# Transformer layer: adaptive norm, windowed and dilated attention, gMLP, feed-forward

A Trainium2 kernel in Tile, and a series of changes to it. Each change is traced through the code, then its result is given.

The kernel runs one layer over three groups of 512 token columns: groups 0 and 1 are the prompt, group 2 the sample. Each fp32 operand of the large products is split into a high and a low float32r part, and the TensorEngine sums the cross products in PSUM. The softmax and value products of a head slot are written as a generator in `self.back` (its scores are written by `flush`), and `tick` writes a few of its steps after each projection tile, so softmax and value products overlap later projections; `weave` alternates two generators. All SBUF and PSUM tiles come from tags with a fixed number of slots, such as two for "rs", "tb", "pp" and "acc" and five for "sc", and the framework orders engines and DMAs by the tiles they touch. A slot passes on when every access to its earlier tile is done, so the order in which the generators are written decides which tile waits for which.

## The inputs

The reference program's inputs, by name, type and shape:

~~~text
x_prompt: float32 [1, 1024, 1024]
x_sample: float32 [1, 512, 1024]
c_prompt: float32 [1, 1024]
c_sample: float32 [1, 1024]
w_ada: float32 [1, 1024, 6144]
b_ada: float32 [1, 6144]
g_pre_mix: float32 [1, 1024]
w_in: float32 [1, 1024, 2816]
w_s: float32 [1, 4, 128, 128]
b_s: float32 [1, 4, 128]
g_gmlp: float32 [1, 256]
w_out: float32 [1, 1024, 1024]
g_post_mix: float32 [1, 1024]
g_pre_ffn: float32 [1, 1024]
w_gu: float32 [1, 1024, 5632]
w_down: float32 [1, 2816, 1024]
g_post_ffn: float32 [1, 1024]
~~~

## The kernel

This version passes the check below.

~~~python
import math
from contextlib import ExitStack
import numpy as np
import concourse.bass as bass
import concourse.tile as tile
from concourse import bass_isa, mybir
F32 = mybir.dt.float32
F32R = mybir.dt.float32r
I32 = mybir.dt.int32
AF = mybir.ActivationFunctionType
ALU = mybir.AluOpType
AX = mybir.AxisListType
PSUM = bass.MemoryType.PSUM
DRAM = bass.MemoryType.DRAM
RED = bass_isa.ReduceOp
D = 1024
KC = 8
NG = 3
TG = 512
DFF = 2816
NJ = DFF // 128
RMS_EPS = 1e-6
LN_EPS = 1e-5
NEG = -1e30
GELU_C = math.sqrt(2.0 / math.pi)
GELU_A = 0.044715
RSQRT_MAGIC = 0x5F3759DF
def alibi(h):
    return float(np.float32(2.0) ** (np.float32(-8.0) * np.float32(h + 1) / np.float32(12)))
def distance_tables():
    k = np.arange(128)[:, None]
    out = []
    w = np.arange(256)[None, :]
    d = np.abs(w - 64 - k)
    out.append(np.where(d <= 64, -d, NEG))
    for b in (-1, 0, 1):
        n = np.arange(128)[None, :]
        d = np.abs(2 * (n - k) + b)
        out.append(np.where(d <= 64, -4 * d, NEG))
    n = np.arange(128)[None, :]
    d = np.abs(n - k)
    out.append(np.where((n - k) % 2 == 0, -8 * d, NEG))
    out.append(np.where((n - k) % 4 == 0, -4 * d, NEG))
    return np.concatenate([np.asarray(o, np.float32) for o in out], axis=1)
def v3(ap, w):
    return ap.rearrange("p (a b) -> p a b", b=w)
def weave(a, b):
    todo = [a, b]
    while todo:
        g = todo.pop(0)
        try:
            next(g)
        except StopIteration:
            continue
        todo.append(g)
        yield
class Group:
    def __init__(self, halves, st, c):
        self.halves = halves
        self.n = TG * len(halves)
        self.st = st
        self.nt = self.n // 128
        self.c = c
class Layer:
    def __init__(self, tc, ctx, a):
        self.tc = tc
        self.nc = tc.nc
        self.a = a
        self.P = Group([0, 1], 8, 0)
        self.S = Group([2], 4, 1)
        pool = lambda name, **kw: ctx.enter_context(tc.tile_pool(name=name, bufs=1, **kw))
        self.cp = pool("cp")
        self.sb = pool("sb")
        self.ps = pool("ps", space=PSUM)
        self.dr = pool("dr", space=DRAM)
        self.mix = self.dr.tile([NG, KC, 128, TG], F32, name="mix")
        self.x1 = self.dr.tile([NG, 128, KC, TG], F32, name="x1")
        self.h = {}
        self.rs2 = {}
        self.pending = []
        self.wlo = 0
        self.ready = {}
        self.ada_due = -RATE[3]
        self.back = []
        self.ada = iter(())
    BUFS = dict(wraw=4, whl=4, h=16, sc=5, qk=4, v=5, st=3, vm=2, pp=2, ta=3, tb=2, tj=1, xc=2, acc=2, rs=2, rq=4, gs=2)
    def t(self, tag, shape, dt=F32):
        return self.sb.tile(shape, dt, tag=tag, name=tag, bufs=self.BUFS[tag])
    def t4(self, tag, dt=F32):
        return self.t(tag, [128, 1024], dt)
    def t2(self, tag, dt=F32):
        return self.t(tag, [128, 512], dt)
    PBUFS = dict(mm=4, st=2, pv=2)
    def p(self, tag):
        return self.ps.tile([128, 512], F32, tag="p" + tag, name="p" + tag, bufs=self.PBUFS[tag])
    def tick(self, n):
        if n < 0:
            self.flush()
        while n and self.back:
            if next(self.back[0], self) is self:
                self.back.pop(0)
            else:
                n -= 1
    def flush(self):
        todo, self.pending = self.pending, []
        with self.tc.high_priority(offset=EARLY["s"]):
            for f in todo:
                f()
    def split(self, hi, lo, src, eng=None):
        self.nc.scalar.copy(hi, src)
        (eng or self.nc.vector).tensor_tensor(out=lo, in0=src, in1=hi.bitcast(F32), op=ALU.subtract)
    def weights(self, src, n=1024, share=0):
        ws = []
        for o in range(0, n, 512):
            e = min(512, n - o)
            w = self.t("whl", [128, 2, 512], F32R)
            raw = self.t2("wraw")
            self.nc.sync.dma_start(out=raw[:, :e], in_=src[:, o:o + e])
            self.wlo = (self.wlo + share) % 4
            eng = self.nc.gpsimd if self.wlo < share else self.nc.vector
            self.split(w[:, 0, :e], w[:, 1, :e], raw[:, :e], eng)
            ws.append(w)
        return ws
    def mm(self, out, lhsT, rhs, start, stop=True):
        self.nc.tensor.matmul(out, lhsT, rhs, start=start, stop=stop, skip_group_check=True)
    def mm3(self, out, w, kcs, hs, first=True, last=True):
        n = len(kcs)
        for i, (k, hk) in enumerate(zip(kcs, hs)):
            o = slice(128 * (k % 4), 128 * (k % 4) + 128)
            wh, wl = w[k // 4][:, 0, o], w[k // 4][:, 1, o]
            self.mm(out, wh, hk[:, 0], first and i == 0, False)
            self.mm(out, wh, hk[:, 1], False, False)
            self.mm(out, wl, hk[:, 0], False, last and i == n - 1)
    def rsqrt(self, y, v, t, ss, scale, eps):
        nc = self.nc
        nc.vector.tensor_scalar(out=v, in0=ss, scalar1=scale, scalar2=eps, op0=ALU.mult, op1=ALU.add)
        nc.vector.tensor_scalar(out=y.bitcast(I32), in0=v.bitcast(I32), scalar1=1, scalar2=None,
                                op0=ALU.arith_shift_right)
        nc.vector.tensor_scalar(out=y.bitcast(I32), in0=y.bitcast(I32), scalar1=-1, scalar2=RSQRT_MAGIC,
                                op0=ALU.mult, op1=ALU.add)
        for _ in range(3):
            nc.vector.tensor_tensor(out=t, in0=y, in1=y, op=ALU.mult)
            nc.vector.scalar_tensor_tensor(out=t, in0=v, scalar=-0.5, in1=t, op0=ALU.mult, op1=ALU.mult)
            nc.vector.scalar_tensor_tensor(out=y, in0=t, scalar=1.5, in1=y, op0=ALU.add, op1=ALU.mult)
    def square_sum(self, squares):
        nc = self.nc
        acc = self.t2("acc")
        for i, sq in enumerate(squares):
            if i == 0:
                sq(acc)
            else:
                t = self.t2("ta")
                sq(t)
                nc.vector.tensor_tensor(out=acc, in0=acc, in1=t, op=ALU.add)
        return acc
    def rms_slow(self, ss):
        self.nc.gpsimd.partition_all_reduce(ss, ss, channels=128, reduce_op=RED.add)
        y = self.t("rs", [128, 512])
        self.rsqrt(y, self.t2("tb"), self.t2("tb"), ss, 1.0 / D, RMS_EPS)
        return y
    def rms(self, ss, keep=True):
        with self.tc.high_priority(offset=EARLY["r"]):
            return self.rms_now(ss, keep)
    def rms_now(self, ss, keep):
        nc = self.nc
        n = ss.shape[-1] // 128
        ps = self.p("st")
        for i in range(n):
            self.mm(ps[:, 2 * i:2 * i + 2], ss[:, 128 * i:128 * i + 128], self.ones.broadcast_to((128, 2)), i == 0)
        y = self.t("rq", [128, 4])[:, :n]
        nc.vector.tensor_scalar(out=y, in0=ps[:, 0:2 * n:2], scalar1=1.0 / D, scalar2=RMS_EPS, op0=ALU.mult, op1=ALU.add)
        nc.gpsimd.tensor_tensor(out=y, in0=y, in1=self.half8[:, :n], op=ALU.pow)
        return self.spread(y, keep) if keep is not None else y
    def spread(self, y, keep):
        nc = self.nc
        n = y.shape[-1]
        dg = self.t2("tb")
        ps = self.p("st")
        for i in range(n):
            o = slice(128 * i, 128 * i + 128)
            nc.scalar.activation(dg[:, o], self.ident, AF.Copy, scale=y[:, i:i + 1])
            self.mm(ps[:, o], self.ones.broadcast_to((128, 128)), dg[:, o], i == 0)
        if not keep:
            return ps
        rs = self.t("rs", [128, 512])
        nc.scalar.copy(rs, ps)
        return rs
    def load_chunk(self, src, tag="xc"):
        x = self.t2(tag)
        self.nc.sync.dma_start(out=x, in_=src)
        return x
    def constants(self):
        nc, a, cp = self.nc, self.a, self.cp
        self.par = cp.tile([128, 96], F32, name="par")
        nc.sync.dma_start(out=self.par, in_=a["par"])
        self.cst = cp.tile([128, 128 + 896], F32, name="cst")
        nc.scalar.dma_start(out=self.cst[:, 0:128], in_=a["cst"][:, 0:128])
        c = self.cst
        self.ident = c[:, 0:128]
        o = 128
        self.D0, self.D1, self.D2 = c[:, o:o + 256], c[:, o + 256:o + 640], c[:, o + 640:o + 768]
        self.D2s = c[:, o + 768:o + 896]
        p = self.par
        self.gains = [p[:, 8 * i:8 * i + 8] for i in range(4)]
        self.b_ada = p[:, 32:80].rearrange("p (m k) -> p m k", k=8)
        cT = v3(p[:, 80:96], 2)
        self.mod = cp.tile([128, 6, 8, 2], F32, name="mod")
        self.G = [cp.tile([128, 8, 2], F32, name=f"G{i}") for i in range(4)]
        self.part = cp.tile([128, 8, 2], F32, name="part")
        self.sbc = cp.tile([128, 2, 512], F32, name="sbc")
        self.ones = cp.tile([128, 1], F32, name="ones")
        nc.gpsimd.memset(self.ones, 1.0)
        self.half8 = cp.tile([128, 8], F32, name="half8")
        nc.gpsimd.memset(self.half8, -0.5)
        self.sil = cp.tile([128, 8, 2], F32, name="sil")
        th = cp.tile([128, 8, 2], F32, name="th")
        nc.scalar.activation(th, cT, AF.Tanh, scale=0.5)
        nc.vector.scalar_tensor_tensor(out=th, in0=th, scalar=1.0, in1=cT, op0=ALU.add, op1=ALU.mult)
        nc.vector.tensor_scalar(out=self.sil, in0=th, scalar1=0.5, scalar2=None, op0=ALU.mult)
    def gmlp_constants(self):
        wraw = self.t2("xc")
        self.nc.sync.dma_start(out=wraw, in_=self.a["ws"])
        self.wsp = self.t("v", [128, 4, 2, 128], F32R)
        self.split(self.wsp[:, :, 0], self.wsp[:, :, 1], v3(wraw, 128))
        self.row = self.t("vm", [128, 264])
        self.nc.sync.dma_start(out=self.row, in_=self.a["row"])
    def finish_mod(self, m, ks):
        nc = self.nc
        for g in range(2):
            nc.vector.tensor_tensor(out=self.mod[:, m, ks, g], in0=self.mod[:, m, ks, g],
                                    in1=self.b_ada[:, m, ks], op=ALU.add)
            i, gain, one = {1: (0, 0, 1.0), 2: (1, 1, 0.0), 4: (2, 2, 1.0), 5: (3, 3, 0.0)}.get(m, (None,) * 3)
            if i is not None:
                nc.vector.scalar_tensor_tensor(out=self.G[i][:, ks, g], in0=self.mod[:, m, ks, g], scalar=one,
                                               in1=self.gains[gain][:, ks], op0=ALU.add, op1=ALU.mult)
    def ada_first(self):
        nc = self.nc
        z = []
        for i in range(2):
            t = self.t("v", [128, 4, 256])
            nc.vector.memset(t, 0.0)
            nc.vector.tensor_copy(t[:, :, 96:98], self.sil[:, 4 * i:4 * i + 4])
            z.append(t)
        for ch in range(4):
            ps = self.p("st")
            for pc in range(4):
                w = self.t("h", [128, 2, 4, 128])
                nc.sync.dma_start(out=w, in_=self.a["wada1"][ch, pc])
                for k2 in range(2):
                    kc = 2 * pc + k2
                    for q in range(4):
                        self.mm(ps[:, 0:128], z[kc // 4][:, kc % 4, 96 - 32 * q:224 - 32 * q], w[:, k2, q],
                                kc == 0 and q == 0, kc == 7 and q == 3)
            tr = self.t2("pp")
            nc.vector.transpose(out=tr[:, 0:128], in_=ps[:, 0:128])
            ks = slice(2 * ch, 2 * ch + 2)
            nc.vector.tensor_copy(self.mod[:, 0:2, ks, :],
                                  tr[:, 0:128].rearrange("p (m k i) -> p m k i", m=2, k=2)[:, :, :, 0:2])
            self.finish_mod(0, ks)
            self.finish_mod(1, ks)
            yield
    def ada_rest(self, ms):
        nc = self.nc
        for hf in range(2):
            for g in range(2):
                t = self.t2("tj")
                s = self.sbc[:, g]
                nc.sync.dma_start(out=s, in_=self.a["crow"][:, g, 512 * hf:512 * hf + 512])
                nc.scalar.activation(t, s, AF.Tanh, scale=0.5)
                nc.vector.scalar_tensor_tensor(out=s, in0=t, scalar=1.0, in1=s, op0=ALU.add, op1=ALU.mult)
                nc.vector.tensor_scalar(out=s, in0=s, scalar1=0.5, scalar2=None, op0=ALU.mult)
            for m in ms:
                for kc in range(8):
                    w = self.t2("wraw")
                    nc.sync.dma_start(out=w, in_=self.a["wada2"][m - 2, kc, :, 512 * hf:512 * hf + 512])
                    for g in range(2):
                        o = self.part[:, kc, g:g + 1] if hf else self.mod[:, m, kc, g:g + 1]
                        nc.vector.scalar_tensor_tensor(out=w if g else self.t2("tj"), in0=w, scalar=1.0,
                                                       in1=self.sbc[:, g], op0=ALU.mult, op1=ALU.mult, accum_out=o)
                    yield
                if hf:
                    nc.vector.tensor_tensor(out=self.mod[:, m], in0=self.mod[:, m], in1=self.part, op=ALU.add)
                    self.finish_mod(m, slice(0, 8))
    def x_stats(self, load):
        nc = self.nc
        def sq(kc):
            def f(out):
                nc.scalar.activation(out, load(kc), AF.Square)
            return f
        return self.rms(self.square_sum([sq(kc) for kc in range(KC)]))
    def x_stats_behind(self, load, rs, gi):
        nc = self.nc
        acc = self.t2("acc")
        for kc in range(KC):
            x = load(kc)
            if kc == 0:
                nc.scalar.activation(acc, x, AF.Square)
            else:
                nc.scalar.activation(x, x, AF.Square)
                nc.vector.tensor_tensor(out=acc, in0=acc, in1=x, op=ALU.add)
            yield
        rs[gi] = self.rms(acc)
    def alongside(self, g):
        self.back.insert(0, weave(self.back.pop(0), g) if self.back else g)
    def modulate(self, load, rs, G, sh, c, hs, eng):
        nc = self.nc
        eng = [nc.gpsimd if e == 'P' else nc.vector for e in eng]
        for kc in range(KC):
            x = load(kc)
            t = self.t2("tb")
            nc.vector.tensor_tensor(out=t, in0=x, in1=rs, op=ALU.mult)
            h = self.t("h", [128, 2, 512], F32R)
            nc.scalar.activation(t, t, AF.Identity, bias=sh[:, kc, c:c + 1], scale=G[:, kc, c:c + 1])
            self.split(h[:, 0], h[:, 1], t, eng[kc % len(eng)])
            hs.append(h)
            yield
    def chunks(self, src):
        return lambda kc: self.load_chunk(src[:, kc])
    def resident(self, src, tags):
        ts = []
        for i, tag in enumerate(tags):
            t = self.t(tag, [128, 2, 512])
            self.nc.sync.dma_start(out=t, in_=src[:, 2 * i:2 * i + 2])
            ts.append(t)
        return lambda kc: ts[kc // 2][:, kc % 2]
    def make_h(self, gi, rs, load, eng):
        self.h[gi] = []
        return self.modulate(load, rs, self.G[0], self.mod[:, 0], 0 if gi < 2 else 1, self.h[gi], eng)
    def project(self, grp, tiles, steps, between=None):
        ws = [self.ready.pop(ti, None) or self.weights(self.a["win"][ti], share=SHARE[grp.c]) for ti, _, _ in tiles]
        for hf, gi in enumerate(grp.halves):
            if hf and between:
                between()
            for w, (_, evac, after) in zip(ws, tiles):
                ps = self.p("mm")
                self.mm3(ps, w, range(KC), self.h[gi])
                self.flush()
                with self.tc.high_priority(offset=EARLY["e"]):
                    evac(hf, ps)
                self.tick(steps)
                if hf == len(grp.halves) - 1:
                    self.pending.append(after)
        self.more_ada(len(tiles) * RATE[grp.c])
    def more_ada(self, n):
        self.ada_due += n
        while self.ada_due >= 1:
            self.ada_due -= 1
            next(self.ada, None)
    def qk_tile(self, grp, s, g, sc):
        nc = self.nc
        n, st = grp.n, grp.st
        qhl = []
        def evac(hf, ps):
            if not qhl:
                qhl.extend(self.t4("qk", F32R) for _ in range(3))
            Q, H, L = qhl
            def dst(t, r):
                if g == 0:
                    return t[r, 512 * hf:512 * hf + 512]
                k = 512 // st
                return t[r, :n].rearrange("p (c n) -> p c n", c=st)[:, :, k * hf:k * hf + k]
            def src(r):
                return ps[r] if g == 0 else ps[r].rearrange("p (n c) -> p c n", c=st)
            lo, up = slice(0, 64), slice(64, 128)
            nc.scalar.activation(dst(Q, lo), src(lo), AF.Copy, scale=0.125)
            nc.vector.scalar_tensor_tensor(out=dst(Q, up), in0=src(lo), scalar=0.125, in1=dst(Q, lo).bitcast(F32),
                                           op0=ALU.mult, op1=ALU.subtract)
            nc.scalar.copy(dst(H, up), src(up))
            nc.vector.tensor_tensor(out=dst(L, lo), in0=src(up), in1=dst(H, up).bitcast(F32), op=ALU.subtract)
            nc.scalar.copy(dst(H, lo), src(up))
            nc.scalar.copy(dst(L, up), dst(L, lo).bitcast(F32))
        return s * 3 + g, evac, lambda: self.scores(grp, s, g, qhl, sc)
    def window(self, grp, T):
        lo, hi = 128 * T - 64, 128 * T + 192
        return max(lo, 0), min(hi, grp.n), lo
    def biased(self, out, table, slope, ps):
        self.nc.vector.scalar_tensor_tensor(out=out, in0=table, scalar=slope, in1=ps, op0=ALU.mult, op1=ALU.add)
    def scores(self, grp, s, g, qhl, sc):
        Q, H, L = qhl
        sc = sc[g]
        slope = alibi(4 * g + s)
        nt, n = grp.nt, grp.n
        if g == 0:
            for j in range(nt // 2):
                ps = self.p("st")
                for i in range(2):
                    T = 2 * j + i
                    q0, q1, base = self.window(grp, T)
                    o = ps[:, 256 * i + q0 - base:256 * i + q1 - base]
                    self.mm(o, H[:, 128 * T:128 * T + 128], Q[:, q0:q1], i == 0)
                    self.mm(o, L[:, 128 * T:128 * T + 128], Q[:, q0:q1], False)
                dst = sc[j // 2][:, 512 * (j % 2):512 * (j % 2) + 512]
                e0 = 64 if j == 0 else 0
                e1 = 192 if j == nt // 2 - 1 else 256
                if e0 == 0 and e1 == 256:
                    self.biased(v3(dst, 256), self.D0[:, None, :].broadcast_to((128, 2, 256)), slope, v3(ps, 256))
                else:
                    self.biased(dst[:, e0:256], self.D0[:, e0:256], slope, ps[:, e0:256])
                    self.biased(dst[:, 256:256 + e1], self.D0[:, 0:e1], slope, ps[:, 256:256 + e1])
        elif g == 1 and grp is self.P:
            Qv = Q.rearrange("p (b r n) -> p r b n", b=2, r=4)
            for r in range(4):
                ps = self.p("st")
                for bk in range(2):
                    c = r + 4 * bk
                    o = ps[:, 256 * bk:256 * bk + 256]
                    self.mm(o, H[:, 128 * c:128 * c + 128], Qv[:, r], bk == 0)
                    self.mm(o, L[:, 128 * c:128 * c + 128], Qv[:, r], False)
                for bk in range(2):
                    o = 512 * (r % 2) + 256 * bk
                    self.biased(sc[r // 2][:, o:o + 256], self.D1[:, 128 - 128 * bk:384 - 128 * bk], slope,
                                ps[:, 256 * bk:256 * bk + 256])
        else:
            if g == 2:
                tab = self.D2 if grp is self.P else self.D2s
            else:
                tab, slope = self.D0[:, 64:192], 4.0 * slope
            for b in range(grp.st // 4):
                ps = self.p("st")
                for i in range(4):
                    c = 4 * b + i
                    o = ps[:, 128 * i:128 * i + 128]
                    self.mm(o, H[:, 128 * c:128 * c + 128], Q[:, 128 * c:128 * c + 128], i == 0)
                    self.mm(o, L[:, 128 * c:128 * c + 128], Q[:, 128 * c:128 * c + 128], False)
                self.biased(v3(sc[:, 512 * b:512 * b + 512], 128),
                            tab[:, None, :].broadcast_to((128, 4, 128)), slope, v3(ps, 128))
    def v_tile(self, grp, ti, strided, out):
        nc = self.nc
        vT = []
        def evac(hf, ps):
            if not vT:
                vT.append(self.t4("vm"))
            nc.scalar.copy(vT[0][:, 512 * hf:512 * hf + 512], ps)
        def after():
            out.extend(self.t("v", [128, 8, 128], F32R) for _ in range(2))
            for b in range(grp.nt // 4):
                ps = self.p("st")
                for i in range(4):
                    T = 4 * b + i
                    src = vT[0][:, T:grp.n:grp.st] if strided else vT[0][:, 128 * T:128 * T + 128]
                    nc.tensor.transpose(ps[:, 128 * i:128 * i + 128], src, self.ident)
                pv = v3(ps, 128)
                for j in range(2):
                    o = out[j][:, 4 * b:4 * b + 4]
                    self.split(o[:, :, 0:64], o[:, :, 64:128], pv[:, :, 64 * j:64 * j + 64])
        return ti, evac, after
    def natural(self, grp, t):
        if grp is self.P:
            return (t.rearrange("p (n b r) -> p r b n", b=2, r=4), t.rearrange("p (n c) -> p c n", c=8))
        v = t[:, :512].rearrange("p (n c) -> p c n", c=4)
        return v, v
    def reduce_keys(self, grp, sc, op, x):
        nc = self.nc
        tt = lambda o, i0, i1: nc.vector.tensor_tensor(out=o, in0=i0, in1=i1, op=op)
        n = grp.n
        s0 = sc[0]
        m = len(s0)
        vs = [t.rearrange("p (t h w) -> p t h w", h=2, w=128) for t in s0]
        nc.vector.tensor_copy(x[:, 0:64], s0[0][:, 64:128])
        nc.vector.tensor_copy(x[:, n - 64:n], s0[-1][:, 896:960])
        for i in range(m):
            o = 64 + 512 * i
            tt(v3(x[:, o:o + 384], 128), vs[i][:, 0:3, 1], vs[i][:, 1:4, 0])
            if i + 1 < m:
                tt(x[:, o + 384:o + 512], vs[i][:, 3, 1], vs[i + 1][:, 0, 0])
        yield
        x1, x2 = self.natural(grp, x)
        if grp is self.P:
            for i in range(2):
                v = sc[1][i].rearrange("p (r k b n) -> p r k b n", k=2, b=2, n=128)
                for bk in range(2):
                    tt(x1[:, 2 * i:2 * i + 2], x1[:, 2 * i:2 * i + 2], v[:, :, bk])
                yield
            tt(x2, x2, v3(sc[2], 128))
        else:
            for i in range(2):
                tt(x1, x1, v3(sc[1 + i], 128))
        yield
    def minus_max(self, grp, sc, M):
        nc = self.nc
        def sub(o, m):
            nc.vector.tensor_tensor(out=o, in0=o, in1=m, op=ALU.subtract)
        n = grp.n
        s0 = sc[0]
        for i, t in enumerate(s0):
            v = t.rearrange("p (t h w) -> p t h w", h=2, w=128)
            q = 512 * i
            if i == 0:
                sub(t[:, 64:128], M[:, 0:64])
                sub(v[:, 1:4, 0], v3(M[:, q + 64:q + 448], 128))
            else:
                sub(v[:, 0:4, 0], v3(M[:, q - 64:q + 448], 128))
            if i == len(s0) - 1:
                sub(v[:, 0:3, 1], v3(M[:, q + 64:q + 448], 128))
                sub(t[:, 896:960], M[:, n - 64:n])
            else:
                sub(v[:, 0:4, 1], v3(M[:, q + 64:q + 576], 128))
            e0, e1 = (64 if i == 0 else 0), (960 if i == len(s0) - 1 else 1024)
            nc.scalar.activation(t[:, e0:e1], t[:, e0:e1], AF.Exp)
            yield
        M1, M2 = self.natural(grp, M)
        if grp is self.P:
            for i in range(2):
                v = sc[1][i].rearrange("p (r k b n) -> p r k b n", k=2, b=2, n=128)
                for bk in range(2):
                    sub(v[:, :, bk], M1[:, 2 * i:2 * i + 2])
                nc.scalar.activation(sc[1][i], sc[1][i], AF.Exp)
                yield
            sub(v3(sc[2], 128), M2)
            nc.scalar.activation(sc[2], sc[2], AF.Exp)
            yield
        else:
            for i in range(2):
                sub(v3(sc[1 + i], 128), M1)
                nc.scalar.activation(sc[1 + i], sc[1 + i], AF.Exp)
                yield
    def softmax(self, grp, sc, out):
        nc = self.nc
        n, m = grp.n, grp.n // 2
        x = self.t4("st")
        yield from self.reduce_keys(grp, sc, ALU.max, x)
        M = self.t4("st")
        nc.gpsimd.partition_all_reduce(M[:, :n], x[:, :n], channels=128, reduce_op=RED.max)
        yield
        yield from self.minus_max(grp, sc, M)
        den = self.t4("st")
        yield from self.reduce_keys(grp, sc, ALU.add, den)
        R = self.t4("st")
        nc.gpsimd.partition_all_reduce(R[:, :n], den[:, :n], channels=128, reduce_op=RED.add)
        out.append(R)
        yield
    def invert(self, grp, R):
        nc = self.nc
        n, m = grp.n, grp.n // 2
        f = self.t2("tb")
        nc.scalar.copy(f[0:64, :m], R[0:64, :m])
        nc.scalar.copy(f[64:128, :m], R[64:128, m:n])
        nc.vector.reciprocal(out=f[:, :m], in_=f[:, :m])
        nc.scalar.copy(R[0:64, :m], f[0:64, :m])
        nc.scalar.copy(R[0:64, m:n], f[64:128, :m])
    def split_p(self, src):
        pp = self.t("pp", [128, 2, 512], F32R)
        n = src.shape[-1]
        with self.tc.high_priority(offset=EARLY["p"]):
            self.split(pp[:, 0, :n], pp[:, 1, :n], src, self.nc.gpsimd)
        return pp
    def weighted(self, pv, out, R):
        nc = self.nc
        t = self.t2("tb")
        nc.scalar.copy(t[0:64], pv[64:128])
        nc.vector.tensor_tensor(out=t[0:64], in0=pv[0:64], in1=t[0:64], op=ALU.add)
        nc.gpsimd.tensor_tensor(out=out, in0=t[0:64] if len(out.shape) == 2 else self.like(t[0:64], out),
                                in1=R, op=ALU.mult)
    def like(self, t, out):
        if len(out.shape) == 3:
            return t.rearrange("p (a b) -> p a b", a=out.shape[1])
        return t.rearrange("p (a b c) -> p a b c", a=out.shape[1], b=out.shape[2])
    def store_mix(self, grp, s, g, mt):
        nc = self.nc
        o = 64 * (s % 2)
        for hf, gi in enumerate(grp.halves):
            nc.sync.dma_start(out=self.mix[gi, 2 * g + s // 2, o:o + 64, :], in_=mt[0:64, 512 * hf:512 * hf + 512])
    def values(self, grp, s, sc, rr, vs):
        n, nt = grp.n, grp.nt
        pvs = [self.p("pv") for _ in grp.halves]
        seen = set()
        def group0(j, pp, e0):
            for i in range(2):
                T = 2 * j + i
                q0, q1, base = self.window(grp, T)
                for b in range(len(pvs)):
                    a0, a1 = max(q0, 512 * b), min(q1, 512 * b + 512)
                    if a0 >= a1:
                        continue
                    for part in range(2):
                        c0 = 256 * i + a0 - base - e0
                        self.mm(pvs[b][:, a0 - 512 * b:a1 - 512 * b], vs(0)[:, T], pp[:, part, c0:c0 + a1 - a0],
                                b not in seen)
                        seen.add(b)
        last = None
        for j in range(nt // 2):
            t = sc[0][j // 2]
            o = 512 * (j % 2)
            e0 = 64 if j == 0 else 0
            e1 = 448 if j == nt // 2 - 1 else 512
            pp = self.split_p(t[:, o + e0:o + e1])
            if last:
                group0(*last)
            last = (j, pp, e0)
            yield
        group0(*last)
        yield
        R = rr[0]
        self.invert(grp, R)
        mt = self.t4("vm")
        for b in range(len(pvs)):
            self.weighted(pvs[b], mt[0:64, 512 * b:512 * b + 512], R[0:64, 512 * b:512 * b + 512])
            yield
        self.store_mix(grp, s, 0, mt)
        R1, R2 = self.natural(grp, R)
        for g in (1, 2):
            mt = self.t4("vm")
            m1, m2 = self.natural(grp, mt)
            if g == 1 and grp is self.P:
                for i in range(2):
                    pv = self.p("pv")
                    pps = []
                    for r in range(2):
                        pps.append(self.split_p(sc[1][i][:, 512 * r:512 * r + 512]))
                        yield
                    for r, pp in enumerate(pps):
                        for bk in range(2):
                            for part in range(2):
                                self.mm(pv[:, 256 * r:256 * r + 256], vs(1)[:, 2 * i + r + 4 * bk],
                                        pp[:, part, 256 * bk:256 * bk + 256], r == 0 and bk == 0 and part == 0)
                    yield
                    self.weighted(pv, m1[0:64, 2 * i:2 * i + 2], R1[0:64, 2 * i:2 * i + 2])
                    yield
            else:
                for b in range(grp.st // 4):
                    pv = self.p("pv")
                    pp = self.split_p(sc[g][:, 512 * b:512 * b + 512])
                    yield
                    for i in range(4):
                        for part in range(2):
                            self.mm(pv[:, 128 * i:128 * i + 128], vs(g)[:, 4 * b + i],
                                    pp[:, part, 128 * i:128 * i + 128], i == 0 and part == 0)
                    yield
                    self.weighted(pv, m2[0:64, 4 * b:4 * b + 4], R2[0:64, 4 * b:4 * b + 4])
                    yield
            self.store_mix(grp, s, g, mt)
    def attention_slot(self, grp, s, keep, steps, between=None):
        sc = {}
        tiles = []
        for g in range(3):
            if grp is self.P:
                sc[g] = [self.t4("sc") for _ in range(2)] if g < 2 else self.t4("sc")
            elif g == 0:
                sc[0] = [self.t4("sc")]
            elif g == 1:
                both = self.t4("sc")
                sc[1], sc[2] = both[:, 0:512], both[:, 512:1024]
            tiles.append(self.qk_tile(grp, s, g, sc))
        v12 = []
        def behind():
            rr = []
            yield from self.softmax(grp, sc, rr)
            while not v12:
                yield
            yield from self.values(grp, s, sc, rr, lambda g: v0[s % 2] if g == 0 else v12[g - 1])
        scored = tiles[-1][2]
        def after():
            scored()
            self.back.append(behind())
        tiles[-1] = tiles[-1][:2] + (after,)
        if s % 2 == 0:
            keep[0] = []
            tiles.append(self.v_tile(grp, 16 + s // 2, False, keep[0]))
        v0 = keep[0]
        tiles.append(self.v_tile(grp, 12 + s, True, v12))
        if grp is self.P and s == 0:
            tiles = [tiles[i] for i in FIRST]
            tiles[:2] = [tiles[:2]]
            tiles[1:] = [[t] for t in tiles[1:]]
        else:
            tiles = [[t] for t in tiles]
        if between:
            tiles[-2:] = [tiles[-2] + tiles[-1]]
        for t in tiles:
            self.project(grp, t, steps, between if t is tiles[-1] else None)
    def gelu2(self, ps, tag):
        nc = self.nc
        t = self.t2(tag)
        nc.scalar.activation(t, ps, AF.Square)
        nc.scalar.activation(t, t, AF.Copy, bias=GELU_C, scale=GELU_A * GELU_C)
        nc.vector.tensor_tensor(out=t, in0=t, in1=ps, op=ALU.mult)
        nc.scalar.activation(t, t, AF.Tanh)
        nc.vector.scalar_tensor_tensor(out=t, in0=t, scalar=1.0, in1=ps, op0=ALU.add, op1=ALU.mult)
        return t
    def gmlp(self, gi, steps):
        nc = self.nc
        self.gmlp_constants()
        wv = [self.weights(self.a["wgv"][i], share=SHARE[2]) for i in range(2)]
        ws = []
        for b in range(2):
            ps = self.p("mm")
            for i in range(2):
                T = 2 * b + i
                for kc in range(KC):
                    hk = self.h[gi][kc][:, :, 128 * T:128 * T + 128]
                    wk = wv[kc // 4][kc % 4 // 2][:, :, 256 * (kc % 2):256 * (kc % 2) + 256]
                    o = ps[:, 256 * i:256 * i + 256]
                    self.mm(o, hk[:, 0], wk[:, 0], i == 0 and kc == 0)
                    self.mm(o, hk[:, 1], wk[:, 0], False)
                    self.mm(o, hk[:, 0], wk[:, 1], False)
            self.flush()
            ws.append(self.gelu2(ps, "ta"))
            self.tick(steps)
        vhs = []
        for b in range(2):
            w = ws[b]
            w3 = v3(w, 64)
            st = self.t("gs", [128, 2, 8])
            nc.vector.tensor_reduce(out=st[:, 0], in_=w3, op=ALU.add, axis=AX.X)
            nc.vector.tensor_scalar(out=st[:, 0], in0=st[:, 0], scalar1=1.0 / 64, scalar2=None, op0=ALU.mult)
            bc = lambda t: t[:, :, None].broadcast_to((128, 8, 64))
            nc.vector.tensor_tensor(out=w3, in0=w3, in1=bc(st[:, 0]), op=ALU.subtract)
            sq = self.p("st")
            nc.scalar.activation(sq, w, AF.Square)
            nc.vector.tensor_reduce(out=st[:, 1], in_=v3(sq, 64), op=ALU.add, axis=AX.X)
            nc.vector.tensor_scalar(out=st[:, 1], in0=st[:, 1], scalar1=1.0 / 64, scalar2=4.0 * LN_EPS,
                                    op0=ALU.mult, op1=ALU.add)
            nc.gpsimd.tensor_tensor(out=st[:, 1], in0=st[:, 1], in1=self.half8, op=ALU.pow)
            nc.vector.tensor_tensor(out=w3, in0=w3, in1=bc(st[:, 1]), op=ALU.mult)
            vh = self.t("pp", [128, 8, 2, 64], F32R)
            self.split(vh[:, :, 0], vh[:, :, 1], w3)
            vhs.append(vh)
        us = []
        for j in range(2):
            w = self.weights(self.a["win"][18 + j], share=SHARE[2])
            ps = self.p("mm")
            self.mm3(ps, w, range(KC), self.h[gi])
            us.append(self.gelu2(ps, "acc"))
        cc = self.t("st", [128, 2, 512])
        for T in range(4):
            pv = self.p("st")
            for g in range(4):
                lhsT = vhs[T // 2][:, 4 * (T % 2) + g].rearrange("p a b -> p (a b)")
                for part in range(2):
                    self.mm(pv[:, 128 * g:128 * g + 128], lhsT, self.wsp[:, g, part], g == 0 and part == 0)
            t = self.t2("ta")
            nc.scalar.copy(t[0:64], pv[64:128])
            pq = pv.rearrange("p (j g t) -> p j g t", j=2, g=2)
            tq = t.rearrange("p (j g t) -> p j g t", j=2, g=2)
            for g2 in range(2):
                nc.vector.tensor_tensor(out=cc[64 * g2:64 * g2 + 64, :, 128 * T:128 * T + 128],
                                        in0=pq[0:64, :, g2], in1=tq[0:64, :, g2], op=ALU.add)
        for j in range(2):
            nc.vector.scalar_tensor_tensor(
                out=v3(cc[:, j], 128), in0=v3(cc[:, j], 128), scalar=self.row[:, 256 + j:257 + j],
                in1=self.row[:, None, 128 * j:128 * j + 128].broadcast_to((128, 4, 128)),
                op0=ALU.mult, op1=ALU.add)
            nc.vector.scalar_tensor_tensor(out=us[j], in0=cc[:, j], scalar=0.5, in1=us[j], op0=ALU.mult, op1=ALU.mult)
            nc.sync.dma_start(out=self.mix[gi, 6 + j], in_=us[j])
        self.tick(2 * steps)
    def post(self, gi, product, G, xsrc, dst, follow, steps):
        nc = self.nc
        c = 0 if gi < 2 else 1
        last = gi == NG - 1 and not follow
        ys = []
        def sq(mt):
            def f(out):
                ps = product(mt)
                if mt % 2 == 0:
                    ys.append(self.t("sc", [128, 2, 512]))
                nc.scalar.activation(ys[-1][:, mt % 2], ps, AF.Copy, scale=G[:, mt, c:c + 1])
                nc.scalar.activation(out, ps, AF.Square)
                self.tick(steps)
            return f
        xs = self.resident(xsrc, ["h"] * 4) if last else None
        ss = self.square_sum([sq(mt) for mt in range(KC)])
        def fin(mt, rs):
            def f(out):
                y = ys[mt // 2][:, mt % 2]
                x = xs(mt) if last else self.load_chunk(xsrc[:, mt], "pp")
                nc.vector.tensor_tensor(out=y, in0=y, in1=rs, op=ALU.mult)
                eng = nc.gpsimd if last and mt % 2 == 0 and mt < 7 else nc.vector
                eng.tensor_tensor(out=y, in0=y, in1=x, op=ALU.add)
                nc.sync.dma_start(out=dst[:, mt], in_=y)
                if out is not None:
                    nc.scalar.activation(out, y, AF.Square)
            return f
        def behind():
            rs = self.rms(ss, keep=follow) if follow or last else self.rms_slow(ss)
            yield
            fs = [fin(mt, rs) for mt in range(KC)]
            if follow:
                t = self.t2("acc")
                for i, f in enumerate(fs):
                    if i == 0:
                        f(t)
                    else:
                        t1 = self.t2("tb")
                        f(t1)
                        nc.vector.tensor_tensor(out=t, in0=t, in1=t1, op=ALU.add)
                    yield
                self.rs2[gi] = self.rms(t, keep=None)
            else:
                for f in fs:
                    f(None)
                    yield
        self.back.append(behind())
    def mix_in(self, gi, hs):
        for kc in range(KC):
            x = self.load_chunk(self.mix[gi, kc])
            h = self.t("h", [128, 2, 512], F32R)
            self.split(h[:, 0], h[:, 1], x, self.nc.gpsimd)
            hs.append(h)
            yield
    def out_proj(self, gi, hs, steps):
        def product(mt):
            w = self.weights(self.a["wout"][mt], share=SHARE[3])
            ps = self.p("mm")
            self.mm3(ps, w, range(KC), hs)
            self.flush()
            self.more_ada(RATE[2])
            return ps
        self.post(gi, product, self.G[1], self.a["x"][gi], self.x1[gi], True, steps)
    HID = ["v"] * 5 + ["qk"] * 4 + ["st"] * 3 + ["vm"] * 2 + ["h"] * 8
    def ffn_in(self, gi, hs):
        yield from self.modulate(self.chunks(self.x1[gi]), self.spread(self.rs2[gi], True), self.G[2], self.mod[:, 3],
                                 0 if gi < 2 else 1, hs, H3)
    def ffn(self, gi, h2, nxt):
        nc = self.nc
        hid = []
        for j in range(NJ):
            if j >= 4:
                next(self.ada, None)
            ps = []
            for i in range(2):
                w = self.weights(self.a["wgu"][2 * j + i])
                p = self.p("mm")
                self.mm3(p, w, range(KC), h2)
                ps.append(p)
            t = self.t2("ta")
            nc.scalar.activation(t, ps[0], AF.Tanh, scale=0.5)
            nc.vector.scalar_tensor_tensor(out=t, in0=t, scalar=1.0, in1=ps[0], op0=ALU.add, op1=ALU.mult)
            nc.vector.scalar_tensor_tensor(out=t, in0=t, scalar=0.5, in1=ps[1], op0=ALU.mult, op1=ALU.mult)
            h = self.t(self.HID[j], [128, 2, 512], F32R)
            self.split(h[:, 0], h[:, 1], t)
            hid.append(h)
            self.tick(1)
        if nxt is not None:
            self.back.append(self.ffn_in(gi + 1, nxt))
        def product(mt):
            ps = self.p("mm")
            for k0 in range(0, NJ, 8):
                n = min(8, NJ - k0)
                w = self.weights(self.a["wdn"][mt, :, 128 * k0:128 * (k0 + n)], 128 * n)
                self.mm3(ps, w, range(n), hid[k0:k0 + n], k0 == 0, k0 + n == NJ)
            return ps
        self.post(gi, product, self.G[3], self.x1[gi], self.a["y"][gi], False, 2)
    def run(self):
        self.constants()
        ada = self.ada_first()
        next(ada)
        load = [self.resident(self.a["x"][0], ["st", "st", "st", "qk"])]
        next(ada)
        rs = {0: self.x_stats(load[0])}
        next(ada)
        for ti in [(0, 1, 2, 16, 12)[i] for i in FIRST[:2]]:
            self.ready[ti] = self.weights(self.a["win"][ti], share=SHARE[0])
        next(ada)
        load.append(self.resident(self.a["x"][1], ["v", "v", "v", "vm"]))
        self.back.append(self.make_h(0, rs[0], load[0], H01))
        self.tick(-1)
        self.nc.sync.dma_start(out=self.cst[:, 128:], in_=self.a["cst"][:, 128:])
        self.back.append(self.make_h(1, self.x_stats(load[1]), load[1], H01))
        self.tick(-1)
        self.ada = self.ada_rest((2, 3, 4))
        keep = {}
        def next_group():
            self.alongside(self.make_h(2, rs[2], self.chunks(self.a["x"][2]), H2))
            self.tick(NT)
        for s in range(4):
            if s == XS:
                self.alongside(self.x_stats_behind(self.chunks(self.a["x"][2]), rs, 2))
            self.attention_slot(self.P, s, keep, 4, next_group if s == 3 else None)
            if s in GM:
                self.gmlp(GM.index(s), GS)
        hs = [[], [], []]
        for s in range(4):
            if s == 3:
                self.back.append(self.mix_in(0, hs[0]))
            self.attention_slot(self.S, s, keep, 6)
            if s == GM2:
                self.gmlp(2, GS)
        self.tick(-1)
        self.back.append(self.mix_in(1, hs[1]))
        self.out_proj(0, hs[0], 4)
        self.back.append(self.mix_in(2, hs[2]))
        self.out_proj(1, hs[1], 4)
        for _ in self.ada:
            pass
        h2 = [[], [], []]
        self.back.append(weave(self.back.pop(), self.ffn_in(0, h2[0])))
        self.out_proj(2, hs[2], 4)
        self.tick(-1)
        self.ada = self.ada_rest((5,))
        for gi in range(NG):
            self.ffn(gi, h2[gi], h2[gi + 1] if gi + 1 < NG else None)
        self.tick(-1)
SHARE = (4, 2, 2, 2)
RATE = (1.25, 1, 1, 4)
XS = 3
FIRST = (3, 4, 0, 1, 2)
H01 = 'P'
H2 = 'V'
H3 = 'P'
EARLY = dict(e=1, r=1, s=1, p=1)
GM = (0, 2)
GM2 = 2
GS = 4
NT = 8
def lay_out(inp):
    f = lambda n: np.asarray(inp[n])
    a = {}
    x = np.concatenate([f("x_prompt").reshape(-1, D), f("x_sample").reshape(-1, D)], 0)
    a["x"] = x.reshape(NG, TG, KC, 128).transpose(0, 3, 2, 1)
    cols = lambda v: v.reshape(-1, 128).T
    c = np.stack([f("c_prompt").reshape(D), f("c_sample").reshape(D)], 1)
    a["par"] = np.concatenate(
        [cols(f(n).reshape(-1)) for n in ("g_pre_mix", "g_post_mix", "g_pre_ffn", "g_post_ffn", "b_ada")]
        + [c.reshape(KC, 128, 2).transpose(1, 0, 2).reshape(128, 16)], 1)
    a["cst"] = np.concatenate([np.eye(128, dtype=np.float32), distance_tables()], 1)
    bs = f("b_s")[0].reshape(2, 2, 1, 128)
    bs = np.broadcast_to(bs, (2, 2, 64, 128)).transpose(1, 2, 0, 3).reshape(128, 256)
    gm = f("g_gmlp").reshape(2, 128).T
    a["row"] = np.concatenate([bs, gm, np.zeros((128, 6), np.float32)], 1)
    a["ws"] = f("w_s")[0].transpose(2, 0, 1).reshape(128, 512)
    wa = f("w_ada")[0].reshape(KC, 128, 6, KC, 128)
    w1 = wa[:, :, 0:2].reshape(4, 2, 128, 2, 4, 2, 4, 32)
    a["wada1"] = w1.transpose(4, 0, 2, 1, 6, 3, 5, 7).reshape(4, 4, 128, 2, 4, 128)
    a["wada2"] = wa[:, :, 2:6].reshape(D, 4, KC, 128).transpose(1, 2, 3, 0)
    a["crow"] = np.broadcast_to(c.T.reshape(1, 2, D), (128, 2, D))
    wi = f("w_in")[0]
    mt = lambda w: w.reshape(-1, 128, w.shape[1]).transpose(1, 0, 2).reshape(128, -1)
    hd = lambda b, h: wi[:, b + 64 * h:b + 64 * h + 64]
    tiles = [np.concatenate([hd(0, 4 * g + s), hd(768, 4 * g + s)], 1) for s in range(4) for g in range(3)]
    tiles += [np.concatenate([hd(1536, 4 + s), hd(1536, 8 + s)], 1) for s in range(4)]
    tiles += [np.concatenate([hd(1536, s), hd(1536, s + 1)], 1) for s in (0, 2)]
    tiles += [wi[:, 2304 + 128 * j:2432 + 128 * j] for j in range(2)]
    a["win"] = np.stack([mt(t) for t in tiles])
    a["wgv"] = np.stack([mt(wi[512 * i:512 * i + 512, 2560:2816]) for i in range(2)])
    wo = f("w_out")[0]
    a["wout"] = np.stack([mt(wo[:, 128 * i:128 * i + 128]) for i in range(8)])
    wg = f("w_gu")[0]
    a["wgu"] = np.stack([mt(wg[:, b + 128 * j:b + 128 * j + 128]) for j in range(NJ) for b in (0, DFF)])
    wd = f("w_down")[0]
    a["wdn"] = np.stack([mt(wd[:, 128 * i:128 * i + 128]) for i in range(8)])
    return {k: np.ascontiguousarray(v) for k, v in a.items()}
def build(tc, a):
    with ExitStack() as ctx:
        Layer(tc, ctx, a).run()
def kernel(**inputs):
    import concourse.bacc as bacc
    from concourse.bass_utils import run_bass_kernel_spmd
    a = lay_out(inputs)
    nc = bacc.Bacc("TRN2", target_bir_lowering=False, num_devices=1)
    aps = {k: nc.dram_tensor("in_" + k, v.shape, mybir.dt.from_np(v.dtype), kind="ExternalInput").ap()
           for k, v in a.items()}
    aps["y"] = nc.dram_tensor("out_y", (NG, 128, KC, TG), F32, kind="ExternalOutput").ap()
    with tile.TileContext(nc, schedule_with_timeline_sim=True) as tc:
        build(tc, aps)
    r = run_bass_kernel_spmd(nc, [{"in_" + k: v for k, v in a.items()}], core_ids=[0])
    y = np.asarray(r.results[0]["out_y"]).transpose(0, 3, 2, 1).reshape(NG * TG, D)
    return (np.ascontiguousarray(y[:1024]).reshape(1, 1024, D), np.ascontiguousarray(y[1024:]).reshape(1, 512, D))
~~~

## The check

Each version is built for the chip and then run in the instruction-level simulator with its race detector on. The run must end, and the outputs must be finite and agree with the reference within bounds. A version can fail by a data race (a PSUM bank conflict among them), a semaphore race, a deadlock, NaN or inf, wrong values, a read of memory that it has not written, or a refusal by the build. The simulator fills memory that was never written with NaN and refuses most reads of bytes that still belong to an earlier tile. Tile gives a tile its slot at its first write; tiles of one tag take their slots in the order in which the code first writes them, while other ready work may be reordered; a deadlock over slots is found when the kernel is built.

## Change 1, to the kernel above

~~~diff
--- before.py
+++ after.py
@@ -290,7 +290,7 @@
         return self.rms(self.square_sum([sq(kc) for kc in range(KC)]))
     def x_stats_behind(self, load, rs, gi):
         nc = self.nc
-        acc = self.t2("acc")
+        acc = self.t2("rs")
         for kc in range(KC):
             x = load(kc)
             if kc == 0:
@@ -302,16 +302,15 @@
         rs[gi] = self.rms(acc)
     def alongside(self, g):
         self.back.insert(0, weave(self.back.pop(0), g) if self.back else g)
-    def modulate(self, load, rs, G, sh, c, hs, eng):
-        nc = self.nc
-        eng = [nc.gpsimd if e == 'P' else nc.vector for e in eng]
+    def modulate(self, load, rs, G, sh, c, hs, eng=None):
+        nc = self.nc
         for kc in range(KC):
             x = load(kc)
             t = self.t2("tb")
             nc.vector.tensor_tensor(out=t, in0=x, in1=rs, op=ALU.mult)
             h = self.t("h", [128, 2, 512], F32R)
             nc.scalar.activation(t, t, AF.Identity, bias=sh[:, kc, c:c + 1], scale=G[:, kc, c:c + 1])
-            self.split(h[:, 0], h[:, 1], t, eng[kc % len(eng)])
+            self.split(h[:, 0], h[:, 1], t, eng)
             hs.append(h)
             yield
     def chunks(self, src):
@@ -323,7 +322,7 @@
             self.nc.sync.dma_start(out=t, in_=src[:, 2 * i:2 * i + 2])
             ts.append(t)
         return lambda kc: ts[kc // 2][:, kc % 2]
-    def make_h(self, gi, rs, load, eng):
+    def make_h(self, gi, rs, load, eng=None):
         self.h[gi] = []
         return self.modulate(load, rs, self.G[0], self.mod[:, 0], 0 if gi < 2 else 1, self.h[gi], eng)
     def project(self, grp, tiles, steps, between=None):
@@ -809,7 +808,7 @@
     HID = ["v"] * 5 + ["qk"] * 4 + ["st"] * 3 + ["vm"] * 2 + ["h"] * 8
     def ffn_in(self, gi, hs):
         yield from self.modulate(self.chunks(self.x1[gi]), self.spread(self.rs2[gi], True), self.G[2], self.mod[:, 3],
-                                 0 if gi < 2 else 1, hs, H3)
+                                 0 if gi < 2 else 1, hs, self.nc.gpsimd)
     def ffn(self, gi, h2, nxt):
         nc = self.nc
         hid = []
@@ -852,15 +851,15 @@
             self.ready[ti] = self.weights(self.a["win"][ti], share=SHARE[0])
         next(ada)
         load.append(self.resident(self.a["x"][1], ["v", "v", "v", "vm"]))
-        self.back.append(self.make_h(0, rs[0], load[0], H01))
+        self.back.append(self.make_h(0, rs[0], load[0], self.nc.gpsimd))
         self.tick(-1)
         self.nc.sync.dma_start(out=self.cst[:, 128:], in_=self.a["cst"][:, 128:])
-        self.back.append(self.make_h(1, self.x_stats(load[1]), load[1], H01))
+        self.back.append(self.make_h(1, self.x_stats(load[1]), load[1], self.nc.gpsimd))
         self.tick(-1)
         self.ada = self.ada_rest((2, 3, 4))
         keep = {}
         def next_group():
-            self.alongside(self.make_h(2, rs[2], self.chunks(self.a["x"][2]), H2))
+            self.alongside(self.make_h(2, rs[2], self.chunks(self.a["x"][2]), H2ENG and self.nc.gpsimd))
             self.tick(NT)
         for s in range(4):
             if s == XS:
@@ -894,9 +893,7 @@
 RATE = (1.25, 1, 1, 4)
 XS = 3
 FIRST = (3, 4, 0, 1, 2)
-H01 = 'P'
-H2 = 'V'
-H3 = 'P'
+H2ENG = False
 EARLY = dict(e=1, r=1, s=1, p=1)
 GM = (0, 2)
 GM2 = 2
~~~

The change takes `acc` in `x_stats_behind` from the "rs" tag instead of "acc", and passes `modulate` an engine object or a false value in place of a letter string. Two things are to be checked: whether the two "rs" slots serve `rs[0]`, `rs[1]`, `acc` and `rs[2]` without a circular wait, and whether `split` receives a usable engine from every caller, `H2ENG` included.

Tag "rs" has two slots. `rs[0]` and `rs[1]` are read only by the eight multiplies each of `make_h(0, ...)` and `make_h(1, ...)`, and `tick(-1)` writes both generators out before attention slot 0. With `XS = 3`, `acc` is first written in slot 3 and takes the slot of `rs[0]`; `rs[2]`, written by `nc.scalar.copy(rs, ps)`, takes that of `rs[1]`. Both wait only for readers written earlier.

`rms` also draws `dg` under "tb" and two "st" tiles. The `behind` of slot 2 enters slot 3 with 8 of its 36 steps left; `weave` writes these at calls 1 to 15 and `rms(acc)` at call 17. Every "tb" tile of that `behind` precedes `dg`, so no circle arises.

`split` uses `(eng or self.nc.vector)`. `ffn_in`, `make_h(0, ...)` and `make_h(1, ...)` pass `self.nc.gpsimd`. `H2ENG and self.nc.gpsimd` with `H2ENG = False` is `False`, which selects the vector engine. The sources are SBUF tiles `t`, which GpSimd may read. Each caller gives a usable engine.

Verdict: it passes the check.

Result: the version passed the check.

## Change 2, on top of change 1

~~~diff
--- before.py
+++ after.py
@@ -290,7 +290,7 @@
         return self.rms(self.square_sum([sq(kc) for kc in range(KC)]))
     def x_stats_behind(self, load, rs, gi):
         nc = self.nc
-        acc = self.t2("rs")
+        acc = self.t2("acc")
         for kc in range(KC):
             x = load(kc)
             if kc == 0:
~~~

The change moves the accumulator `acc` of `x_stats_behind` from the tag "rs" to the tag "acc", whose two slots `square_sum` and `gmlp` also use. Two things are to be checked: whether every earlier holder of an "acc" slot is released without waiting on this accumulator, and whether `acc` keeps its running sum until `rms` has read it to make `rs[2]`.

Tag "acc" has two slots. Before slot 3 its tiles come from `x_stats` for groups 0 and 1 and from `us` in `gmlp(0)` and `gmlp(1)`, two per call. The holders that `acc` meets are `us[0]` and `us[1]` of `gmlp(1)`. Their last reader, `nc.sync.dma_start(out=self.mix[gi, 6 + j], in_=us[j])`, is written before slot 3, while `acc` is first written by a tick inside slot 3. Nothing in `gmlp(1)` reads `acc` or `rs[2]`, so the holders leave without it.

For `kc == 0` the Square writes `acc`; the other seven chunks are squared in place and added to it. Its last readers are the four matmuls of `rms_now`, one per 128 columns. Slot 3 draws no other "acc" tile; the next are `us` of `gmlp(2)`, of which the second takes this slot after those matmuls.

`weave` gives `x_stats_behind` every second call, so its ninth `next`, which sets `rs[2]`, falls within 18 calls. Slot 3 makes 8 + 8 + 8 = 24 before `next_group` reads `rs[2]`. The sum is kept until it is used.

Verdict: it passes the check.

Result: the version passed the check.

## Change 3, to the kernel above

~~~diff
--- before.py
+++ after.py
@@ -762,16 +762,15 @@
         def fin(mt, rs):
             def f(out):
                 y = ys[mt // 2][:, mt % 2]
-                x = xs(mt) if last else self.load_chunk(xsrc[:, mt], "pp")
+                x = self.load_chunk(xsrc[:, mt], "pp")
                 nc.vector.tensor_tensor(out=y, in0=y, in1=rs, op=ALU.mult)
-                eng = nc.gpsimd if last and mt % 2 == 0 and mt < 7 else nc.vector
-                eng.tensor_tensor(out=y, in0=y, in1=x, op=ALU.add)
+                nc.vector.tensor_tensor(out=y, in0=y, in1=x, op=ALU.add)
                 nc.sync.dma_start(out=dst[:, mt], in_=y)
                 if out is not None:
                     nc.scalar.activation(out, y, AF.Square)
             return f
         def behind():
-            rs = self.rms(ss, keep=follow) if follow or last else self.rms_slow(ss)
+            rs = self.rms(ss) if follow else self.rms_slow(ss)
             yield
             fs = [fin(mt, rs) for mt in range(KC)]
             if follow:
~~~

The change makes the last group's `fin` load x through "pp" and add on the vector engine, and takes its scale from `rms_slow`; the `resident` call that makes `xs` stays. Two things are to be checked: whether the "h" tiles of `xs`, now without a reader, still obtain and release their slots, and whether `rms_slow` gives every partition the full sum of `ss` before `fin` reads `rs`.

`xs = self.resident(xsrc, ["h"] * 4) if last else None` writes four "h" tiles by DMA. In `ffn(2, ...)` the 16 "h" slots hold the eight tiles of `h2[2]` and the eight last entries of `HID`. The four new tiles follow in tag order and take slots of `h2[2]`, whose readers are the `mm3` calls over "wgu", all written before `post`. Each DMA therefore waits only for earlier code. With no reader, the DMA is the tile's only access, and no later "h" tile waits for its slot.

`square_sum` leaves in each partition of `ss` the squares of eight `mt` rows. `partition_all_reduce(ss, ss, channels=128, reduce_op=RED.add)` sums 128 partitions, so every partition holds 8 × 128 = 1024 = `D` terms. `rsqrt` reads `ss`, scales by `1.0 / D`, and refines `y` by three Newton steps; `y` is a full 128 × 512 "rs" tile.

`fin` multiplies by this `y`, so the tracked dependency through `ss` and `y` puts it after the reduction. It then adds the same `xsrc[:, mt]`, now read through the two "pp" slots.

Verdict: it passes the check.

Result: the version passed the check.

## Change 4, on top of change 1

~~~diff
--- before.py
+++ after.py
@@ -891,7 +891,7 @@
         self.tick(-1)
 SHARE = (4, 2, 2, 2)
 RATE = (1.25, 1, 1, 4)
-XS = 3
+XS = 2
 FIRST = (3, 4, 0, 1, 2)
 H2ENG = False
 EARLY = dict(e=1, r=1, s=1, p=1)
~~~

The change sets `XS` to 2, so `x_stats_behind` for group 2 is woven in one attention slot earlier, the slot that `gmlp(1)` follows. Two things are to be checked: whether `acc` and `rs[2]` hold their "rs" slots undisturbed until `make_h` has used `rs[2]`, and whether the "xc" loads of `x_stats_behind` and `gmlp_constants` can share two slots without a circular wait.

`acc` takes the "rs" slot of `rs[0]`, and `rs[2]` that of `rs[1]`. Up to `make_h(2, ...)` neither the attention slots nor `gmlp(1)` draw another "rs" tile: both stay undisturbed. Under "xc", the eight chunks precede `wraw` and leave once their squares are in `acc`. `wraw` waits for `wsp`, a "v" tile behind those of slot 2's first `v_tile`, which are filled from "st" tiles. So "xc" stalls behind "st".

Slot 2 starts with 8 steps of slot 1's `behind` written. After call 16, `flush` writes the scores of `g == 1`; `r` 2 and 3 hold both "st" slots until `biased` writes `sc[1][1]`. Call 18 writes `rms(acc)`: its `ps` is the next "st" tile, its `dg` the next "tb" tile. `invert`, step 21 of that `behind`, draws "tb" later.

Slot 2's `sc[1][1]` waits for slot 1's, which `split_p` must read. `split_p` needs one of two "pp" slots, held for matmuls into a third "pv" tile. Both "pv" slots wait for `weighted`, whose `t` follows `dg`. `dg` needs `ps`, and `ps` needs an "st" slot. The circle closes.

Verdict: it deadlocks.

Result: the version deadlocked.

~~~text
DeadlockException: Deadlock detected!
Tile xc_3375 (needed by I-3376, InstDMACopy from kernel.py::190) is waiting for a slot of tag 'xc' (without tag= or offset=, a tile's tag is its name) of pool 'sb' (bufs=2); all of that tag's slots are held by xc_2580, xc_3367.
Tile pp_2395 (needed by I-2396, InstTensorCopy from kernel.py::110) is waiting for a slot of tag 'pp' (without tag= or offset=, a tile's tag is its name) of pool 'sb' (bufs=2); all of that tag's slots are held by pp_2309, pp_2312.
Tile pst_2217 (needed by I-2218, InstMatmult from kernel.py::125) is waiting for a slot of tag 'pst' (without tag= or offset=, a tile's tag is its name) of pool 'ps' (bufs=2); all of that tag's slots are held by pst_2187, pst_2194.
[cut]
~~~

## Change 5, on top of change 3

~~~diff
--- before.py
+++ after.py
@@ -103,17 +103,17 @@
                 n -= 1
     def flush(self):
         todo, self.pending = self.pending, []
-        with self.tc.high_priority(offset=EARLY["s"]):
+        with self.tc.high_priority(offset=1):
             for f in todo:
                 f()
     def split(self, hi, lo, src, eng=None):
         self.nc.scalar.copy(hi, src)
         (eng or self.nc.vector).tensor_tensor(out=lo, in0=src, in1=hi.bitcast(F32), op=ALU.subtract)
-    def weights(self, src, n=1024, share=0):
+    def weights(self, src, n=1024, share=0, tag="whl"):
         ws = []
         for o in range(0, n, 512):
             e = min(512, n - o)
-            w = self.t("whl", [128, 2, 512], F32R)
+            w = self.t(tag, [128, 2, 512], F32R)
             raw = self.t2("wraw")
             self.nc.sync.dma_start(out=raw[:, :e], in_=src[:, o:o + e])
             self.wlo = (self.wlo + share) % 4
@@ -125,6 +125,7 @@
         self.nc.tensor.matmul(out, lhsT, rhs, start=start, stop=stop, skip_group_check=True)
     def mm3(self, out, w, kcs, hs, first=True, last=True):
         n = len(kcs)
+        assert len(hs) == n
         for i, (k, hk) in enumerate(zip(kcs, hs)):
             o = slice(128 * (k % 4), 128 * (k % 4) + 128)
             wh, wl = w[k // 4][:, 0, o], w[k // 4][:, 1, o]
@@ -159,14 +160,17 @@
         self.rsqrt(y, self.t2("tb"), self.t2("tb"), ss, 1.0 / D, RMS_EPS)
         return y
     def rms(self, ss, keep=True):
-        with self.tc.high_priority(offset=EARLY["r"]):
+        with self.tc.high_priority(offset=1):
             return self.rms_now(ss, keep)
     def rms_now(self, ss, keep):
         nc = self.nc
-        n = ss.shape[-1] // 128
+        ss = ss if isinstance(ss, list) else [ss]
+        n = ss[0].shape[-1] // 128
         ps = self.p("st")
-        for i in range(n):
-            self.mm(ps[:, 2 * i:2 * i + 2], ss[:, 128 * i:128 * i + 128], self.ones.broadcast_to((128, 2)), i == 0)
+        for j, s in enumerate(ss):
+            for i in range(n):
+                self.mm(ps[:, 2 * i:2 * i + 2], s[:, 128 * i:128 * i + 128], self.ones.broadcast_to((128, 2)),
+                        i == 0 and j == 0, j == len(ss) - 1)
         y = self.t("rq", [128, 4])[:, :n]
         nc.vector.tensor_scalar(out=y, in0=ps[:, 0:2 * n:2], scalar1=1.0 / D, scalar2=RMS_EPS, op0=ALU.mult, op1=ALU.add)
         nc.gpsimd.tensor_tensor(out=y, in0=y, in1=self.half8[:, :n], op=ALU.pow)
@@ -316,12 +320,15 @@
             yield
     def chunks(self, src):
         return lambda kc: self.load_chunk(src[:, kc])
-    def resident(self, src, tags):
+    def resident_tiles(self, src, tags):
         ts = []
         for i, tag in enumerate(tags):
             t = self.t(tag, [128, 2, 512])
             self.nc.sync.dma_start(out=t, in_=src[:, 2 * i:2 * i + 2])
             ts.append(t)
+        return ts
+    def resident(self, src, tags):
+        ts = self.resident_tiles(src, tags)
         return lambda kc: ts[kc // 2][:, kc % 2]
     def make_h(self, gi, rs, load, eng):
         self.h[gi] = []
@@ -335,7 +342,7 @@
                 ps = self.p("mm")
                 self.mm3(ps, w, range(KC), self.h[gi])
                 self.flush()
-                with self.tc.high_priority(offset=EARLY["e"]):
+                with self.tc.high_priority(offset=1):
                     evac(hf, ps)
                 self.tick(steps)
                 if hf == len(grp.halves) - 1:
@@ -541,7 +548,7 @@
     def split_p(self, src):
         pp = self.t("pp", [128, 2, 512], F32R)
         n = src.shape[-1]
-        with self.tc.high_priority(offset=EARLY["p"]):
+        with self.tc.high_priority(offset=1):
             self.split(pp[:, 0, :n], pp[:, 1, :n], src, self.nc.gpsimd)
         return pp
     def weighted(self, pv, out, R):
@@ -757,7 +764,9 @@
                 nc.scalar.activation(out, ps, AF.Square)
                 self.tick(steps)
             return f
-        xs = self.resident(xsrc, ["h"] * 4) if last else None
+        if last:
+            self.post_last(sq, ys, product, G, xsrc, dst)
+            return
         ss = self.square_sum([sq(mt) for mt in range(KC)])
         def fin(mt, rs):
             def f(out):
@@ -789,6 +798,23 @@
                     f(None)
                     yield
         self.back.append(behind())
+    def post_last(self, sq, ys, product, G, xsrc, dst):
+        nc = self.nc
+        xs = self.resident_tiles(xsrc, ["h"] * 4)
+        ss = self.square_sum([sq(mt) for mt in range(KC - 1)])
+        for i, ps in enumerate(product(KC - 1, True)):
+            o = slice(256 * i, 256 * i + 256)
+            with self.tc.high_priority(offset=1):
+                nc.scalar.activation(ys[-1][:, 1, o], ps, AF.Copy, scale=G[:, KC - 1, 1:2])
+                t = self.t2("ta")[:, 0:256]
+                nc.scalar.activation(t, ps, AF.Square)
+                rs = self.rms([ss[:, o], t], keep=False)[:, None, 0:256].broadcast_to((128, 2, 256))
+            for j in range(4):
+                y = ys[j][:, :, o]
+                nc.vector.tensor_tensor(out=y, in0=y, in1=rs, op=ALU.mult)
+                eng = nc.gpsimd if j % 2 == 0 else nc.vector
+                eng.tensor_tensor(out=y, in0=y, in1=xs[j][:, :, o], op=ALU.add)
+                nc.sync.dma_start(out=dst[:, 2 * j:2 * j + 2, o], in_=y)
     def mix_in(self, gi, hs):
         for kc in range(KC):
             x = self.load_chunk(self.mix[gi, kc])
@@ -831,13 +857,23 @@
             self.tick(1)
         if nxt is not None:
             self.back.append(self.ffn_in(gi + 1, nxt))
-        def product(mt):
+        def product(mt, halves=False):
             ps = self.p("mm")
+            ws = []
             for k0 in range(0, NJ, 8):
                 n = min(8, NJ - k0)
-                w = self.weights(self.a["wdn"][mt, :, 128 * k0:128 * (k0 + n)], 128 * n)
-                self.mm3(ps, w, range(n), hid[k0:k0 + n], k0 == 0, k0 + n == NJ)
-            return ps
+                w = self.weights(self.a["wdn"][mt, :, 128 * k0:128 * (k0 + n)], 128 * n, tag="h" if halves and k0 < 16 else "whl")
+                ws.append((w, n, k0))
+                if not halves:
+                    self.mm3(ps, w, range(n), hid[k0:k0 + n], k0 == 0, k0 + n == NJ)
+            return by_halves(ws, ps) if halves else ps
+        def by_halves(ws, ps):
+            for i in range(2):
+                o = slice(256 * i, 256 * i + 256)
+                ps = ps if i == 0 else self.p("mm")
+                for w, n, k0 in ws:
+                    self.mm3(ps[:, 0:256], w, range(n), [h[:, :, o] for h in hid[k0:k0 + n]], k0 == 0, k0 + n == NJ)
+                yield ps[:, 0:256]
         self.post(gi, product, self.G[3], self.x1[gi], self.a["y"][gi], False, 2)
     def run(self):
         self.constants()
~~~

The change gives the last group its own `post_last`, which computes the final down-projection tile in two column halves, with some weights under tag "h", and normalises each half separately. Two things are to be checked: whether sixteen "h" slots hold the live `hid` tiles, `xs` and these weights together, and whether `rms_now` accumulates both list entries into each column pair of `ps`.

`HID` puts eight `hid` tiles under "h", `resident_tiles` adds four, and `product(KC - 1, True)` uses "h" for `k0` 0 and 8, two tiles each: 8 + 4 + 4 = 16. For `k0` 16 the 768 columns take two of the four "whl" slots. All are 128 × 2 × 512 words of 4 bytes. The eight new "h" tiles take the slots of `h2[2]`, whose readers, the "wgu" products, are written before `post`. So sixteen slots hold them all.

In `rms_now` both entries are 256 columns wide, so `n` is 2. Only `i == 0 and j == 0` starts. The Trainium skill's page "PSUM — Partial Sum Buffer" says that such a matmul clears the bits of the whole bank, and that later ones overwrite where a bit is clear and add where it is set. Columns 0:2 are started and 2:4 overwritten by `ss`; the squares `t` then add to both pairs.

`ss` covers seven rows of tiles and `t` the eighth, 1024 terms in all. Each half writes `ys[-1][:, 1, o]` before its multiplies, and the DMAs cover eight rows by 2 × 256 columns.

Verdict: it passes the check.

Result: the version passed the check.
